# A change to a kernel

A Trainium2 kernel in Tile. Each change is traced through the code before it is run; then its result is given, and at the end why.

## The inputs

From the reference program:

~~~python
D_MODEL = 1024
BATCH = 1
SEQ = 256
DEPTH = 1
N_HEADS_ATT = 8
HEAD_DIM_ATT = 64
ATT_WIDTH = N_HEADS_ATT * HEAD_DIM_ATT
MOBA_BLOCK = 256
MOBA_TOPK = 3
MOBA_QCHUNK = 16
N_HEADS_RW = 8
HEAD_DIM_RW = 64
RW_WIDTH = N_HEADS_RW * HEAD_DIM_RW
DECAY_LORA = 64
ICLR_LORA = 64
VMIX_LORA = 32
RW_SHIFT_WIDTH = 3 * RW_WIDTH + DECAY_LORA + ICLR_LORA
IN_WIDTHS = (ATT_WIDTH, ATT_WIDTH, ATT_WIDTH, ATT_WIDTH, RW_SHIFT_WIDTH, RW_WIDTH, D_MODEL, D_MODEL)
D_IN = 4 * ATT_WIDTH + RW_SHIFT_WIDTH + RW_WIDTH + 2 * D_MODEL
RMS_EPS = 1e-6
GN_EPS = 64e-5
L2_EPS = 1e-12
NEG_INF = -1e30
kernel_name = "hybrid_moba_rwkv7_gated_block"
_drawn_inputs = setup_inputs
def setup_inputs(seed: int = 0) -> dict:
    key = jax.random.key(seed)
    ks = jax.random.split(key, 24)
    f32 = jnp.float32
    L, D, Lv = DEPTH, D_MODEL, DEPTH - 1
    def nrm(k, shape, scale):
        return jax.random.normal(k, shape, f32) * scale
    return {
        "x": nrm(ks[0], (BATCH, SEQ, D), 1.0),
        "norm_pre": 1.0 + nrm(ks[1], (L, D), 0.05),
        "norm_post": 1.0 + nrm(ks[2], (L, D), 0.05),
        "w_in": nrm(ks[3], (L, D, D_IN), D ** -0.5),
        "rw_mu": jax.random.uniform(ks[4], (L, RW_SHIFT_WIDTH), f32, 0.0, 1.0),
        "rw_w0": jax.random.uniform(ks[5], (L, RW_WIDTH), f32, -6.0, 0.5),
        "rw_w_up": nrm(ks[6], (L, DECAY_LORA, RW_WIDTH), 0.1 * DECAY_LORA ** -0.5),
        "rw_a0": nrm(ks[7], (L, RW_WIDTH), 0.5),
        "rw_a_up": nrm(ks[8], (L, ICLR_LORA, RW_WIDTH), 0.5 * ICLR_LORA ** -0.5),
        "rw_k_k": 0.85 + nrm(ks[9], (L, RW_WIDTH), 0.05),
        "rw_k_a": 1.0 + nrm(ks[10], (L, RW_WIDTH), 0.05),
        "rw_r_k": nrm(ks[11], (L, RW_WIDTH), 0.1),
        "rw_ln_g": 1.0 + nrm(ks[12], (L, RW_WIDTH), 0.05),
        "rw_ln_b": nrm(ks[13], (L, RW_WIDTH), 0.02),
        "rw_vmix_down": nrm(ks[14], (Lv, D, VMIX_LORA), D ** -0.5),
        "rw_vmix_mu": jax.random.uniform(ks[15], (Lv, VMIX_LORA), f32, 0.0, 1.0),
        "rw_vmix_up": nrm(ks[16], (Lv, VMIX_LORA, RW_WIDTH), 0.5 * VMIX_LORA ** -0.5),
        "rw_vmix0": nrm(ks[17], (Lv, RW_WIDTH), 0.5),
        "w_up_att": nrm(ks[18], (L, ATT_WIDTH, D), ATT_WIDTH ** -0.5),
        "w_up_rw": nrm(ks[19], (L, RW_WIDTH, D), RW_WIDTH ** -0.5),
        "w_out": nrm(ks[20], (L, D, D), D ** -0.5),
    }
def setup_inputs(seed=0):
    import zlib
    import numpy as np
    out = dict(_drawn_inputs(seed))
    spreads = {}
    factors = {'rw_w_up': 8.0, 'rw_ln_b': 4.428}
    for name, (base, spread) in spreads.items():
        noise = np.random.default_rng([zlib.crc32(name.encode()), seed]).standard_normal(out[name].shape)
        drawn = base * np.exp(spread * noise) if base else spread * noise
        out[name] = __import__('jax').numpy.asarray(drawn.astype(out[name].dtype))
    for name, factor in factors.items():
        out[name] = (out[name] * factor).astype(out[name].dtype)
    return out
~~~

## The kernel

This version passes the check below.

~~~python
from contextlib import ExitStack
import concourse.bass as bass
import concourse.tile as tile
from concourse import mybir
from concourse.masks import make_identity
from concourse._compat import with_exitstack
F32 = mybir.dt.float32
F32R = mybir.dt.float32r
I32 = mybir.dt.int32
AF = mybir.ActivationFunctionType
ALU = mybir.AluOpType
PSUM = bass.MemoryType.PSUM
DRAM = bass.MemoryType.DRAM
P = 128
T = 256
D = 1024
KD = D // P
NP = 4
C = 64
NCH = T // C
DECAY_SCALE = 0.6065306597126334
RMS_EPS = 1e-6
GN_EPS = 64e-5
BIG = 1e33
DMA_SLOTS, SUB_STEPS = 3, 2
LOOKAHEAD = 3
PV_NPRE, PV_MU, PV_W0, PV_A0, PV_KK, PV_KA, PV_RK, PV_LNG, PV_LNB = 0, 8, 21, 25, 29, 33, 37, 41, 45
PV_N = 49
@with_exitstack
def block_kernel(ctx: ExitStack, tc: tile.TileContext, x, wp, pv, lora, npost, out, dbg=None):
    nc = tc.nc
    const = ctx.enter_context(tc.tile_pool(name="const", bufs=1))
    wraw_p = ctx.enter_context(tc.tile_pool(name="wraw", bufs=4))
    whi_p = ctx.enter_context(tc.tile_pool(name="whi", bufs=3))
    wlo_p = ctx.enter_context(tc.tile_pool(name="wlo", bufs=3))
    tmp = ctx.enter_context(tc.tile_pool(name="tmp", bufs=2))
    ps_mm = ctx.enter_context(tc.tile_pool(name="ps_mm", bufs=3, space=PSUM))
    ps_sm = ctx.enter_context(tc.tile_pool(name="ps_sm", bufs=5, space=PSUM))
    dram = ctx.enter_context(tc.tile_pool(name="dscratch", bufs=1, space=DRAM))
    def mmps():
        return ps_mm.tile([P, 512], F32, name="mmps")
    def smps():
        return ps_sm.tile([P, 512], F32, name="smps")
    def ct(shape, name, dt=F32):
        return const.tile(shape, dt, name=name)
    def tt(shape, name, dt=F32, bufs=None):
        return tmp.tile(shape, dt, name=name, **({} if bufs is None else {"bufs": bufs}))
    def tg():
        return tmp.tile([P, T], F32, name="gen", bufs=10)
    def p4(ps):
        return ps[:, 0:NP * C].rearrange("p (q n) -> p q n", q=NP)
    nc.scalar.preload_act_table_set("sqrt_and_others")
    xt = [tt([P, D], "slot") for _ in range(2)]
    for i in range(2):
        nc.sync.dma_start(out=xt[i], in_=x[i * P:(i + 1) * P, :])
    pvt = ct([P, PV_N], "pvt")
    nc.scalar.dma_start(out=pvt, in_=pv)
    lor = ct([P, 512], "lor")
    def pvc(off, j):
        return pvt[:, off + j:off + j + 1]
    ident = ct([P, P], "ident")
    make_identity(nc, ident)
    eps_rms = ct([P, 1], "eps_rms")
    nc.gpsimd.memset(eps_rms, RMS_EPS)
    eps_gn = ct([P, 1], "eps_gn")
    nc.gpsimd.memset(eps_gn, GN_EPS)
    onesb = ct([P, P], "onesb")
    nc.gpsimd.memset(onesb, 0.0)
    nc.gpsimd.memset(onesb[0:64, 0:64], 1.0)
    nc.gpsimd.memset(onesb[64:128, 64:128], 1.0)
    cent = ct([P, 64], "cent")
    for h in range(2):
        nc.gpsimd.tensor_scalar(out=cent[64 * h:64 * h + 64, :], in0=ident[64 * h:64 * h + 64, 64 * h:64 * h + 64],
                                scalar1=1.0, scalar2=-1.0 / 64, op0=ALU.mult, op1=ALU.add)
    msk = ct([P, P], "msk")
    nc.gpsimd.memset(msk, 1.0)
    for h in range(2):
        nc.gpsimd.affine_select(out=msk[64 * h:64 * h + 64, 0:64], in_=msk[64 * h:64 * h + 64, 0:64], pattern=[[1, 64]],
                                compare_op=ALU.is_gt, fill=0.0, base=0, channel_multiplier=-1)
        nc.gpsimd.affine_select(out=msk[64 * h:64 * h + 64, 64:128], in_=msk[64 * h:64 * h + 64, 64:128], pattern=[[1, 64]],
                                compare_op=ALU.is_ge, fill=0.0, base=0, channel_multiplier=-1)
    rst = ct([P, T], "rst")
    nc.gpsimd.memset(rst, 1.0)
    nc.gpsimd.memset(rst.rearrange("p (c t) -> p c t", c=NCH)[:, :, 0:1], 0.0)
    dist = ct([P, T], "dist")
    nc.gpsimd.iota(dist, pattern=[[-1, T]], base=P, channel_multiplier=1, allow_small_or_imprecise_dtypes=True)
    nc.gpsimd.affine_select(out=dist, in_=dist, pattern=[[-1, T]], compare_op=ALU.is_ge, fill=BIG, base=P, channel_multiplier=1)
    qsc = ct([P, NP], "qsc")
    for h in range(8):
        nc.gpsimd.memset(qsc[64 * (h % 2):64 * (h % 2) + 64, h // 2:h // 2 + 1], -0.125 * 2.0 ** (h + 1))
    omu = ct([P, 13], "omu")
    nc.vector.tensor_scalar(out=omu, in0=pvt[:, PV_MU:PV_MU + 13], scalar1=-1.0, scalar2=1.0, op0=ALU.mult, op1=ALU.add)
    oka = ct([P, 4], "oka")
    nc.vector.tensor_scalar(out=oka, in0=pvt[:, PV_KA:PV_KA + 4], scalar1=-1.0, scalar2=1.0, op0=ALU.mult, op1=ALU.add)
    ready = []
    issued = [0]
    last_split = []
    def split_tiles(b):
        if b >= wp.shape[0] - 4:
            return last_split.pop(0)
        return whi_p.tile([P, 1024], F32R, name="whi"), wlo_p.tile([P, 1024], F32R, name="wlo")
    def wblock():
        while len(ready) < LOOKAHEAD and issued[0] < wp.shape[0]:
            raw = wraw_p.tile([P, 1024], F32, name="wraw")
            nc.sync.dma_start(out=raw, in_=wp[issued[0]])
            issued[0] += 1
            hi, lo = split_tiles(issued[0] - 1)
            n = 4 if issued[0] == 1 else 1
            for q in range(n):
                qs = slice(q * 1024 // n, (q + 1) * 1024 // n)
                nc.scalar.copy(out=hi[:, qs], in_=raw[:, qs])
                nc.vector.tensor_tensor(out=lo[:, qs], in0=raw[:, qs], in1=hi[:, qs], op=ALU.subtract)
            ready.append((hi, lo))
        return ready.pop(0)
    def mm3(o, lh, ll, rh, rl, first, last):
        nc.tensor.matmul(out=o, lhsT=lh, rhs=rh, start=first, stop=False)
        nc.tensor.matmul(out=o, lhsT=lh, rhs=rl, start=False, stop=False)
        nc.tensor.matmul(out=o, lhsT=ll, rhs=rh, start=False, stop=last)
    hh = ct([P, KD, T], "hh", F32R)
    hl = ct([P, KD, T], "hl", F32R)
    ss = ct([P, 4], "ss")
    rs = ct([P, 2], "rs")
    sq = [tt([P, NCH, P], "ar").rearrange("p a b -> p (a b)") for _ in range(2)]
    for i in range(2):
        nc.scalar.activation(out=sq[0], in_=xt[i][:, 0:512], func=AF.Square, accum_out=ss[:, 2 * i:2 * i + 1])
        nc.vector.scalar_tensor_tensor(out=sq[1], in0=xt[i][:, 512:D], scalar=1.0, in1=xt[i][:, 512:D], op0=ALU.mult, op1=ALU.mult,
                                       accum_out=ss[:, 2 * i + 1:2 * i + 2])
        nc.vector.tensor_tensor(out=rs[:, i:i + 1], in0=ss[:, 2 * i:2 * i + 1], in1=ss[:, 2 * i + 1:2 * i + 2], op=ALU.add)
        nc.scalar.activation(out=rs[:, i:i + 1], in_=rs[:, i:i + 1], func=AF.Sqrt, scale=1.0 / D, bias=eps_rms)
        nc.vector.reciprocal(out=rs[:, i:i + 1], in_=rs[:, i:i + 1])
    for j in range(0, KD, 2):
        cs_ = slice(j * P, (j + 2) * P)
        nc.scalar.activation(out=xt[0][:, cs_], in_=xt[0][:, cs_], func=AF.Copy if False else AF.Identity, scale=rs[:, 0:1])
        nc.vector.tensor_scalar(out=xt[1][:, cs_], in0=xt[1][:, cs_], scalar1=rs[:, 1:2], scalar2=None, op0=ALU.mult)
        for jj in (j, j + 1):
            ps = smps()
            for i in range(2):
                nc.tensor.transpose(out=ps[:, i * P:(i + 1) * P], in_=xt[i][:, jj * P:(jj + 1) * P], identity=ident)
            nc.scalar.activation(out=hh[:, jj, :], in_=ps[:, 0:T], func=AF.Identity, scale=pvc(PV_NPRE, jj))
            nc.vector.scalar_tensor_tensor(out=hl[:, jj, :], in0=ps[:, 0:T], scalar=pvc(PV_NPRE, jj), in1=hh[:, jj, :],
                                           op0=ALU.mult, op1=ALU.subtract)
    nc.scalar.dma_start(out=lor, in_=lora)
    def proj_tile():
        hi, lo = wblock()
        ps = mmps()
        for k in range(KD):
            mm3(ps[:, 0:T], hi[:, k * P:(k + 1) * P], lo[:, k * P:(k + 1) * P], hh[:, k, :], hl[:, k, :], k == 0, k == KD - 1)
        return ps[:, 0:T]
    def shift(ps, m, dst):
        nc.scalar.activation(out=dst, in_=ps, func=AF.Identity, scale=omu[:, m:m + 1])
        nc.vector.scalar_tensor_tensor(out=dst[:, 1:T], in0=ps[:, 0:T - 1], scalar=pvc(PV_MU, m), in1=dst[:, 1:T],
                                       op0=ALU.mult, op1=ALU.add)
    ARE = ct([P, NP, NCH, P], "ARE")
    ARO = ct([P, NP, NCH, P], "ARO")
    SCE = ct([P, NP, NCH, P], "SCE")
    SCO = ct([P, NP, NCH, P], "SCO")
    BK = ct([P, NP, NCH, 3 * C], "BK")
    BKt = ct([P, 3, 2, NP, C], "BKt")
    SVE = ct([P, NCH, NP, C], "SVE")
    SVO = ct([P, NCH, NP, C], "SVO")
    UVE = ct([P, NCH, NP, C], "UVE")
    UVO = ct([P, NCH, NP, C], "UVO")
    X64 = ct([P, NP, NCH, C], "X64")
    Gc = ct([P, NP, NCH, 1], "Gc")
    bonv = ct([P, NP, T], "bonv")
    gz = ct([P, NP, T], "gz")
    nc.gpsimd.memset(SVE[0:64, 0], 0.0)
    nc.gpsimd.memset(SVO[64:128, 0], 0.0)
    nc.gpsimd.memset(X64[32:64, :, :, 0:32], 0.0)
    nc.gpsimd.memset(X64[96:128, :, :, 0:32], 0.0)
    wda = ct([P, T], "wda")
    sgs, aas = [], []
    def c4(ap):
        return ap.rearrange("p (c t) -> p c t", c=NCH)
    def lora_phase():
        ps = proj_tile()
        shift(ps, 12, wda)
        nc.scalar.activation(out=wda[0:64, :], in_=wda[0:64, :], func=AF.Tanh)
        for p in range(NP):
            pl = smps()
            nc.tensor.matmul(out=pl[:, 0:T], lhsT=lor[0:64, p * P:(p + 1) * P], rhs=wda[0:64, :], start=True, stop=True)
            sg = tt([P, T], "sg", bufs=4)
            nc.scalar.activation(out=sg, in_=pl[:, 0:T], func=AF.Sigmoid, bias=pvc(PV_W0, p))
            pa = smps()
            nc.tensor.matmul(out=pa[:, 0:T], lhsT=lor[64:128, p * P:(p + 1) * P], rhs=wda[64:128, :], start=True, stop=True)
            aa = tt([P, T], "aa", bufs=4)
            nc.scalar.activation(out=aa, in_=pa[:, 0:T], func=AF.Sigmoid, bias=pvc(PV_A0, p))
            sgs.append(sg)
            aas.append(aa)
    ks, rs_, vs = [None] * NP, [None] * NP, [None] * NP
    def k_phase(p):
        ps = proj_tile()
        k = tt([P, T], "k")
        shift(ps, 4 + p, k)
        ks[p] = k
    def r_phase(p):
        ps = proj_tile()
        r = tt([P, T], "r")
        shift(ps, p, r)
        rs_[p] = r
    def v_phase(p):
        ps = proj_tile()
        v = tt([P, T], "v")
        shift(ps, 8 + p, v)
        vs[p] = v
    def pair_phase(p):
        cs = tg()
        nc.vector.tensor_tensor_scan(out=cs, data0=rst, data1=sgs[p], initial=0.0, op0=ALU.mult, op1=ALU.add)
        Gl = tt([P, NCH, C + 1], "Gl")
        nc.gpsimd.memset(Gl[:, :, 0:1], 1.0)
        nc.scalar.activation(out=Gl[:, :, 1:C + 1], in_=c4(cs), func=AF.Exp, scale=-DECAY_SCALE)
        nc.gpsimd.tensor_copy(out=Gc[:, p], in_=Gl[:, :, C:C + 1])
        gi = tg()
        nc.scalar.activation(out=gi, in_=cs, func=AF.Exp, scale=DECAY_SCALE)
        yield
        k2 = tg()
        nc.scalar.activation(out=k2, in_=ks[p], func=AF.Square, scale=pvc(PV_KK, p))
        pn = smps()
        nc.tensor.matmul(out=pn[:, 0:T], lhsT=onesb, rhs=k2, start=True, stop=True)
        rn = tg()
        nc.vector.tensor_scalar(out=rn, in0=pn[:, 0:T], scalar1=1e-24, scalar2=None, op0=ALU.max)
        nc.vector.reciprocal(out=rn, in_=rn)
        kap = tg()
        nc.scalar.activation(out=kap, in_=ks[p], func=AF.Identity, scale=pvc(PV_KK, p))
        km = tg()
        nc.scalar.activation(out=km, in_=aas[p], func=AF.Identity, scale=pvc(PV_KA, p), bias=oka[:, p:p + 1])
        nc.vector.tensor_tensor(out=km, in0=km, in1=ks[p], op=ALU.mult)
        yield
        ar = tt([P, NCH, P], "ar")
        nc.vector.scalar_tensor_tensor(out=ar[:, :, 0:C], in0=c4(kap), scalar=-1.0, in1=Gl[:, :, 0:C], op0=ALU.mult, op1=ALU.mult)
        nc.vector.tensor_tensor(out=ar[:, :, C:2 * C], in0=c4(rs_[p]), in1=Gl[:, :, 1:C + 1], op=ALU.mult)
        nc.sync.dma_start(out=ARE[0:64, p], in_=ar[0:64])
        nc.sync.dma_start(out=ARO[64:128, p], in_=ar[64:128])
        yield
        nc.vector.tensor_tensor(out=BK[:, p, :, C:2 * C], in0=c4(km), in1=c4(gi), op=ALU.mult)
        nc.vector.tensor_tensor(out=kap, in0=kap, in1=aas[p], op=ALU.mult)
        nc.vector.tensor_tensor(out=gi, in0=gi, in1=rn, op=ALU.mult)
        nc.vector.tensor_tensor(out=BK[:, p, :, 0:C], in0=c4(kap), in1=c4(gi), op=ALU.mult)
        nc.sync.dma_start(out=BK[64:128, p, :, 2 * C:3 * C], in_=BK[64:128, p, :, 0:C])
        yield
        rk = tg()
        nc.vector.scalar_tensor_tensor(out=rk, in0=rs_[p], scalar=pvc(PV_RK, p), in1=km, op0=ALU.mult, op1=ALU.mult)
        pb = smps()
        nc.tensor.matmul(out=pb[:, 0:T], lhsT=onesb, rhs=rk, start=True, stop=True)
        nc.vector.tensor_tensor(out=bonv[:, p, :], in0=pb[:, 0:T], in1=vs[p], op=ALU.mult)
        yield
        pvv = smps().rearrange("p (c n) -> p c n", c=8)
        for c in range(NCH):
            nc.tensor.matmul(out=pvv[64:128, c, :], lhsT=vs[p][0:64, c * C:(c + 1) * C], rhs=cent[0:64, :], start=True, stop=True)
            nc.tensor.matmul(out=pvv[0:64, c, :], lhsT=vs[p][64:128, c * C:(c + 1) * C], rhs=cent[64:128, :], start=True, stop=True)
        for sl, a, b in ((slice(64, 128), SVE, UVE), (slice(0, 64), SVO, UVO)):
            nc.scalar.copy(out=a[sl, :, p, :], in_=pvv[sl, 0:NCH, :])
            nc.sync.dma_start(out=b[sl, :, p, :], in_=a[sl, :, p, :])
        yield
        for h, kd, sct in ((0, ARE, SCE), (1, ARO, SCO)):
            bs = slice(64 * h, 64 * h + 64)
            kr = slice(64 - 64 * h, 128 - 64 * h)
            sc = smps().rearrange("p (c n) -> p c n", c=NCH)
            for c in range(NCH):
                nc.tensor.matmul(out=sc[:, c, :], lhsT=BK[bs, p, c, C * h:C * h + P], rhs=ar[bs, c, :], start=True, stop=True)
            nc.vector.tensor_tensor(out=sct[:, p], in0=sc, in1=msk.unsqueeze(1).broadcast_to([P, NCH, P]), op=ALU.mult)
            nc.sync.dma_start(out=kd[kr, p], in_=sct[kr, p])
            yield
    def bkt_phase(c):
        for h in range(2):
            sl = slice(64 * h, 64 * h + 64)
            ps = p4(smps())
            for p in range(NP):
                nc.tensor.transpose(out=ps[:, p, :], in_=BK[sl, p, c, C * h:C * h + P], identity=ident[sl, sl])
            nc.scalar.copy(out=BKt[:, c, h], in_=ps)
    def inverse_phase():
        dn = dram.tile([64, 32, 32], F32, name="dn")
        dx = dram.tile([64, 32, 32], F32, name="dx")
        dt_ = dram.tile([64, 32, 32], F32, name="dt")
        for q in range(4):
            o = 32 * (q % 2)
            nc.sync.dma_start(out=dn[16 * q:16 * q + 16].rearrange("b s t -> s b t"),
                              in_=[SCE, SCO][q // 2][32 * q:32 * q + 32, :, :, o:o + 32].rearrange("s p c t -> s (p c) t"))
        fl = tt([P, 32, 32], "slot")[0:64]
        nc.sync.dma_start(out=fl, in_=dn)
        tb = tt([P, 32, 32], "slot")[0:64]
        nc.gpsimd.memset(tb, 0.0)
        nc.gpsimd.memset(tb.rearrange("b s t -> b (s t)")[:, 0:1024:33], 1.0)
        for c in range(DMA_SLOTS):
            if c < NCH - 1:
                bkt_phase(c)
            yield
        for s in range(31):
            n = 31 - s
            pr = tg()[0:64, 0:n * (s + 1)].rearrange("b (t j) -> b t j", j=s + 1)
            nc.vector.tensor_tensor(out=pr, in0=fl[:, s, s + 1:32].unsqueeze(2).broadcast_to([64, n, s + 1]),
                                    in1=tb[:, s, 0:s + 1].unsqueeze(1).broadcast_to([64, n, s + 1]), op=ALU.mult)
            nc.vector.tensor_tensor(out=tb[:, s + 1:32, 0:s + 1], in0=tb[:, s + 1:32, 0:s + 1], in1=pr, op=ALU.add)
            if s % SUB_STEPS == SUB_STEPS - 1:
                yield
        xb = tt([P, 32, 32], "slot")[0:64]
        nc.scalar.copy(out=xb, in_=tb.rearrange("b t j -> b j t"))
        nc.scalar.dma_start(out=dx, in_=xb)
        nc.scalar.dma_start(out=dt_, in_=tb)
        for q in range(4):
            o = 32 * (q % 2)
            nc.scalar.dma_start(out=X64[32 * q:32 * q + 32, :, :, o:o + 32].rearrange("s p c t -> s (p c) t"),
                                in_=dx[16 * q:16 * q + 16].rearrange("b s t -> s b t"))
            if q % 2 == 0:
                nc.scalar.dma_start(out=X64[32 * q:32 * q + 32, :, :, 32:64].rearrange("s p c t -> s (p c) t"),
                                    in_=dt_[16 * q:16 * q + 16].rearrange("b s t -> s b t"))
        for _ in range(DMA_SLOTS):
            yield
        yps = smps().rearrange("p (q c n) -> p q c n", q=NP, c=NCH)
        for p in range(NP):
            for c in range(NCH):
                for r0 in (0, 64):
                    nc.tensor.matmul(out=yps[r0 + 32:r0 + 64, p, c, :], lhsT=[SCE, SCO][r0 // 64][r0:r0 + 32, p, c, 32:64], rhs=X64[r0:r0 + 32, p, c, 32:64],
                                     start=True, stop=True)
        ysb = tt([P, NP, NCH, 32], "ysb", bufs=1)
        nc.scalar.copy(out=ysb[32:64], in_=yps[32:64])
        nc.vector.tensor_copy(out=ysb[96:128], in_=yps[96:128])
        yield
        xps = smps().rearrange("p (q c n) -> p q c n", q=NP, c=NCH)
        for p in range(NP):
            for c in range(NCH):
                for r0 in (0, 64):
                    nc.tensor.matmul(out=xps[r0:r0 + 32, p, c, :], lhsT=ysb[r0 + 32:r0 + 64, p, c, :],
                                     rhs=X64[r0 + 32:r0 + 64, p, c, 32:64], start=True, stop=True)
        nc.scalar.copy(out=X64[0:32, :, :, 32:64], in_=xps[0:32])
        nc.vector.tensor_copy(out=X64[64:96, :, :, 32:64], in_=xps[64:96])
        yield
    EV = (slice(0, 64), ARE, SVE, UVE, SCE)
    OD = (slice(64, 128), ARO, SVO, UVO, SCO)
    def chunk_phase(c):
        w = p4(smps())
        for p in range(NP):
            for fs, AR, SV, UV, SC in (EV, OD):
                nc.tensor.matmul(out=w[fs, p, :], lhsT=AR[:, p, c, 0:C], rhs=SV[:, c, p, :], start=True, stop=True)
        wsb = p4(tg())
        nc.scalar.copy(out=wsb, in_=w)
        yield
        u = p4(smps())
        for p in range(NP):
            for fs, AR, SV, UV, SC in (EV, OD):
                nc.tensor.matmul(out=u[fs, p, :], lhsT=X64[fs, p, c, :], rhs=wsb[fs, p, :], start=True, stop=True)
        nc.scalar.copy(out=UVE[0:64, c], in_=u[0:64])
        nc.vector.tensor_copy(out=UVO[64:128, c], in_=u[64:128])
        yield
        if c < NCH - 1:
            s = p4(smps())
            for p in range(NP):
                for h, (fs, AR, SV, UV, SC) in enumerate((EV, OD)):
                    nc.tensor.matmul(out=s[fs, p, :], lhsT=BKt[:, c, h, p, :], rhs=UV[:, c, p, :], start=True, stop=True)
            for fs, AR, SV, UV, SC in (EV, OD):
                gc = Gc[fs, :, c, :].broadcast_to([64, NP, C])
                dst = SV[fs, c + 1]
                nc.vector.tensor_tensor(out=dst, in0=s[fs], in1=SV[fs, c], op=ALU.add)
                nc.vector.tensor_tensor(out=dst, in0=dst, in1=gc, op=ALU.mult)
        o = p4(smps())
        for p in range(NP):
            for fs, AR, SV, UV, SC in (EV, OD):
                nc.tensor.matmul(out=o[fs, p, :], lhsT=SV[:, c, p, :], rhs=AR[:, p, c, C:2 * C], start=True, stop=False)
                nc.tensor.matmul(out=o[fs, p, :], lhsT=UV[fs, c, p, :], rhs=SC[fs, p, c, C:2 * C], start=False, stop=True)
        osb, o2 = p4(tg()), p4(tg())
        nc.scalar.activation(out=o2, in_=o, func=AF.Square)
        nc.scalar.copy(out=osb, in_=o)
        tails.append((c, osb, o2))
        yield
    tails = []
    def norm_chunk(c, osb, o2):
        ts = slice(c * C, (c + 1) * C)
        vps = p4(smps())
        nc.tensor.matmul(out=vps, lhsT=onesb, rhs=o2, start=True, stop=True)
        rv = o2
        nc.scalar.activation(out=rv, in_=vps, func=AF.Sqrt, scale=1.0 / 64, bias=eps_gn)
        nc.vector.reciprocal(out=rv, in_=rv)
        nc.vector.tensor_tensor(out=osb, in0=osb, in1=rv, op=ALU.mult)
        nc.vector.tensor_tensor(out=osb, in0=osb, in1=gz[:, :, ts], op=ALU.mult)
        nc.vector.tensor_tensor(out=osb, in0=osb, in1=bonv[:, :, ts], op=ALU.add)
        split(osb, yb[0][:, :, ts], yb[1][:, :, ts])
    def norm_phase():
        while tails:
            norm_chunk(*tails.pop(0))
            yield
    qT = ct([P, NP, T], "qT")
    kT = ct([P, NP, T], "kT")
    vtk = ct([P, 2, 512], "vtk")
    yah = ct([P, NP, T], "yah", F32R)
    yal = ct([P, NP, T], "yal", F32R)
    def av_phase():
        pa = [mmps(), mmps()]
        for b in range(4):
            hi, lo = wblock()
            for i in range(2):
                for kk in range(2):
                    k = 2 * b + kk
                    ts = slice(i * P, (i + 1) * P)
                    wsl = slice(kk * 512, (kk + 1) * 512)
                    mm = [(hh, hi), (hl, hi), (hh, lo)]
                    for n, (a, w) in enumerate(mm):
                        nc.tensor.matmul(out=pa[i], lhsT=a[:, k, ts], rhs=w[:, wsl], start=(k == 0 and n == 0), stop=(k == KD - 1 and n == 2))
            if b < 3:
                yield
        for i in range(2):
            nc.scalar.copy(out=vtk[:, i, :], in_=pa[i])
        yield
    att_o = {}
    lgs, pts = {}, {}
    def att_scores(h):
        p, sl = h // 2, slice(64 * (h % 2), 64 * (h % 2) + 64)
        s = smps()
        nc.tensor.matmul(out=s[:, 0:P], lhsT=qT[sl, p, 0:P], rhs=kT[sl, p, 0:P], start=True, stop=True)
        nc.tensor.matmul(out=s[:, P:P + T], lhsT=qT[sl, p, P:T], rhs=kT[sl, p, :], start=True, stop=True)
        lg = tt([P, 384], "lg")
        mn = tt([P, 2], "mn", bufs=3)
        nc.vector.tensor_tensor_reduce(out=lg[:, 0:P], in0=s[:, 0:P], in1=dist[:, P:T], scale=1.0, scalar=3e38,
                                       op0=ALU.add, op1=ALU.min, accum_out=mn[:, 0:1])
        nc.vector.tensor_tensor_reduce(out=lg[:, P:P + T], in0=s[:, P:P + T], in1=dist, scale=1.0, scalar=3e38,
                                       op0=ALU.add, op1=ALU.min, accum_out=mn[:, 1:2])
        sl_ = 2.0 ** -(h + 1)
        nc.gpsimd.tensor_scalar(out=mn, in0=mn, scalar1=sl_, scalar2=None, op0=ALU.mult)
        l = tt([P, 2], "l", bufs=3)
        nc.scalar.activation(out=lg[:, 0:P], in_=lg[:, 0:P], func=AF.Exp, scale=-sl_, bias=mn[:, 0:1], accum_out=l[:, 0:1])
        nc.scalar.activation(out=lg[:, P:P + T], in_=lg[:, P:P + T], func=AF.Exp, scale=-sl_, bias=mn[:, 1:2], accum_out=l[:, 1:2])
        nc.vector.reciprocal(out=l, in_=l)
        nc.vector.tensor_scalar(out=lg[:, 0:P], in0=lg[:, 0:P], scalar1=l[:, 0:1], scalar2=None, op0=ALU.mult)
        nc.vector.tensor_scalar(out=lg[:, P:P + T], in0=lg[:, P:P + T], scalar1=l[:, 1:2], scalar2=None, op0=ALU.mult)
        lgs[h] = lg
    def att_transpose(h):
        tp = smps()
        for b in range(3):
            nc.tensor.transpose(out=tp[:, b * P:(b + 1) * P], in_=lgs[h][:, b * P:(b + 1) * P], identity=ident)
        pts[h] = tt([P, 384], "pt")
        nc.scalar.copy(out=pts[h], in_=tp[:, 0:384])
    def att_values(h):
        p, sl = h // 2, slice(64 * (h % 2), 64 * (h % 2) + 64)
        pt = pts[h]
        if h % 2 == 0:
            att_o[p] = smps()
        o = att_o[p]
        nc.tensor.matmul(out=o[sl, 0:T], lhsT=vtk[:, 0, h * 64:(h + 1) * 64], rhs=pt[:, 0:T], start=True, stop=False)
        nc.tensor.matmul(out=o[sl, P:T], lhsT=vtk[:, 1, h * 64:(h + 1) * 64], rhs=pt[:, T:384], start=False, stop=True)
        if h % 2 == 1:
            att_o[p] = tt([P, T], "sg", bufs=4)
            nc.scalar.copy(out=att_o[p], in_=o[:, 0:T])
    def att_phase():
        for h in range(10):
            if h < 8:
                att_scores(h)
            if 1 <= h < 9:
                att_transpose(h - 1)
            if h >= 2:
                att_values(h - 2)
            yield
    def silu(ps, sg):
        nc.scalar.activation(out=sg, in_=ps, func=AF.Sigmoid)
        nc.vector.tensor_tensor(out=sg, in0=ps, in1=sg, op=ALU.mult)
        return sg
    def split(src, hi, lo):
        nc.scalar.copy(out=hi, in_=src)
        nc.vector.tensor_tensor(out=lo, in0=src, in1=hi, op=ALU.subtract)
    uac = []
    yb, us = [], []
    def gate(dst):
        nc.scalar.activation(out=dst, in_=proj_tile(), func=AF.Sigmoid)
    def up_pair(j0, yh, yl, done):
        hi, lo = wblock()
        for j in range(2):
            ps = mmps()[:, 0:T]
            for k in range(NP):
                ws = slice((j * NP + k) * P, (j * NP + k + 1) * P)
                mm3(ps, hi[:, ws], lo[:, ws], yh[:, k, :], yl[:, k, :], k == 0, k == NP - 1)
            done(j0 + j, ps)
    def ua(j):
        return uac[j // NP][:, j % NP, :]
    grw = []
    def up_att_done(j, ps):
        nc.vector.tensor_tensor(out=ua(j), in0=ps, in1=ua(j), op=ALU.mult)
    def up_rw_done(j, ps):
        g = grw[0][:, j, :]
        nc.vector.tensor_tensor(out=g, in0=ps, in1=g, op=ALU.mult)
        nc.vector.tensor_tensor(out=g, in0=g, in1=ua(j), op=ALU.add)
        split(g, us[0][:, j, :], us[1][:, j, :])
    class Lane:
        def __init__(self):
            self.gens = []
        def step(self):
            n = 0
            while self.gens:
                g, rate = self.gens[0]
                if n >= rate:
                    return
                try:
                    next(g)
                    n += 1
                except StopIteration:
                    self.gens.pop(0)
        def drain(self):
            while self.gens:
                self.step()
    rw, att = Lane(), Lane()
    def main():
        lora_phase()
        yield
        for p in range(NP):
            k_phase(p)
            yield
            r_phase(p)
            yield
            v_phase(p)
            rw.gens.append((pair_phase(p), 2))
            yield
        rw.gens += [(inverse_phase(), 1)] + [(chunk_phase(c), 1) for c in range(NCH)] + [(norm_phase(), 1)]
        yield from av_phase()
        for p in range(NP):
            ps = proj_tile()
            nc.scalar.activation(out=qT[:, p, :], in_=ps, func=AF.Identity, scale=qsc[:, p:p + 1])
            yield
            ps = proj_tile()
            nc.scalar.copy(out=kT[:, p, :], in_=ps)
            if p == 0:
                att.gens.append((att_phase(), 1))
            yield
        for p in range(NP):
            at = att_o[p]
            nc.vector.tensor_tensor(out=at, in0=at, in1=silu(proj_tile(), tg()), op=ALU.mult)
            split(at, yah[:, p, :], yal[:, p, :])
            yield
        for p in range(NP):
            z = silu(proj_tile(), tg())
            nc.scalar.activation(out=gz[:, p, :], in_=z, func=AF.Identity, scale=pvc(PV_LNG, p))
            nc.vector.scalar_tensor_tensor(out=bonv[:, p, :], in0=bonv[:, p, :], scalar=pvc(PV_LNB, p), in1=z, op0=ALU.add, op1=ALU.mult)
            yield
        att.drain()
        yb.extend([tt([P, NP, T], "slot", F32R) for _ in range(2)])
        uac.extend([ct([P, NP, T], "qT"), ct([P, NP, T], "kT")])
        for j in range(0, KD, 2):
            for n in range(2):
                gate(ua(j + n))
                yield
            up_pair(j, yah, yal, up_att_done)
            yield
        grw.append(ct([P, 3, NCH, T], "BK").rearrange("p a c t -> p (a c) t"))
        for j in range(KD):
            gate(grw[0][:, j, :])
            yield
        rw.drain()
        us.extend([ct([P, KD, T], "ARE", F32R), ct([P, KD, T], "ARO", F32R)])
        for j in range(0, KD, 2):
            up_pair(j, yb[0], yb[1], up_rw_done)
            yield
    for _ in main():
        for lane in (rw, att):
            lane.step()
    uh, ul = us
    res = [ct([P, D], "SVE"), ct([P, D], "SVO")]
    for i in range(2):
        nc.sync.dma_start(out=res[i], in_=x[i * P:(i + 1) * P, :])
    npo = ct([P, D], "X64")
    nc.gpsimd.dma_start(out=npo, in_=npost.partition_broadcast(P))
    yall = ct([P, 2, D], "SCE")
    lt = [ct([P, 2, D], n, F32R) for n in ("hh", "hl", "SCO")] + [ct([P, 1, D], n, F32R) for n in ("qT", "kT")]
    last_split.extend([(lt[0][:, 0], lt[2][:, 0]), (lt[0][:, 1], lt[2][:, 1]), (lt[1][:, 0], lt[3][:, 0]), (lt[1][:, 1], lt[4][:, 0])])
    sso = ct([P, 2, 3], "sso")
    def out_mm(ps, b, hi, lo, i, c0, n):
        ts = slice(i * P, (i + 1) * P)
        for kk in range(2):
            k = 2 * b + kk
            wsl = slice(kk * 512 + c0, kk * 512 + c0 + n)
            for m, (a, w) in enumerate([(uh, hi), (ul, hi), (uh, lo)]):
                nc.tensor.matmul(out=ps, lhsT=a[:, k, ts], rhs=w[:, wsl], start=(k == 0 and m == 0), stop=(k == KD - 1 and m == 2))
    def collect(ps, i, c0, n, s):
        junk = tt([P, 512], "ar")[:, 0:n]
        nc.scalar.activation(out=junk, in_=ps, func=AF.Square, accum_out=sso[:, i, s:s + 1])
        nc.vector.tensor_tensor(out=yall[:, i, c0:c0 + n], in0=ps, in1=npo[:, c0:c0 + n], op=ALU.mult)
    def finish(i, parts):
        r = tt([P, 1], "rfin")
        nc.vector.tensor_reduce(out=r, in_=sso[:, i, 0:parts], op=ALU.add, axis=mybir.AxisListType.X)
        nc.scalar.activation(out=r, in_=r, func=AF.Sqrt, scale=1.0 / D, bias=eps_rms)
        nc.vector.reciprocal(out=r, in_=r)
        for n in range(2):
            cs_ = slice(n * 512, (n + 1) * 512)
            nc.vector.scalar_tensor_tensor(out=yall[:, i, cs_], in0=yall[:, i, cs_], scalar=r, in1=res[i][:, cs_], op0=ALU.mult, op1=ALU.add)
            (nc.sync if n == 0 else nc.scalar).dma_start(out=out[i * P:(i + 1) * P, cs_], in_=yall[:, i, cs_])
    py = [mmps(), mmps()]
    for b in range(4):
        hi, lo = wblock()
        for i in range(2):
            out_mm(py[i], b, hi, lo, i, 0, 512)
    for i in range(2):
        collect(py[i], i, 0, 512, 0)
    blocks = [wblock() for _ in range(4)]
    ps = mmps()
    for b in range(4):
        out_mm(ps, b, *blocks[b], 0, 0, 512)
    collect(ps, 0, 512, 512, 1)
    finish(0, 2)
    for q in range(2):
        ps = mmps()[:, 0:T]
        for b in range(4):
            out_mm(ps, b, *blocks[b], 1, q * T, T)
        collect(ps, 1, 512 + q * T, T, 1 + q)
    finish(1, 3)
    if dbg is not None:
        dbg(nc, locals())
def pack(inputs):
    import numpy as np
    a = {k: np.asarray(v) for k, v in inputs.items()}
    w = a["w_in"][0].reshape(KD, P, -1)
    feat = lambda c0: w[:, :, c0:c0 + P].transpose(1, 0, 2).reshape(P, 1024)
    wide = lambda m, c0, b: m[2 * b:2 * b + 2, :, c0:c0 + 512].transpose(1, 0, 2).reshape(P, 1024)
    blocks = [feat(2048 + 1536)]
    for p in range(NP):
        for c0 in (2048 + 512, 2048, 2048 + 1024):
            blocks.append(feat(c0 + p * P))
    blocks += [wide(w, 1024, b) for b in range(4)]
    for p in range(NP):
        for c0 in (0, 512):
            blocks.append(feat(c0 + p * P))
    for c0 in (1536, 3712):
        for p in range(NP):
            blocks.append(feat(c0 + p * P))
    ups = []
    for n in ("w_up_att", "w_up_rw"):
        u = a[n][0].reshape(NP, P, KD, P)
        ups.append([u[:, :, j:j + 2].transpose(1, 2, 0, 3).reshape(P, 1024) for j in range(0, KD, 2)])
    for j in range(0, KD, 2):
        blocks += [feat(4224 + (j + n) * P) for n in range(2)]
        blocks.append(ups[0][j // 2])
    blocks += [feat(5248 + j * P) for j in range(KD)] + ups[1]
    wo = a["w_out"][0].reshape(KD, P, D)
    blocks += [wide(wo, n * 512, b) for n in range(2) for b in range(4)]
    wp = np.stack(blocks)
    cols = [a[n][0].reshape(-1, P) for n in ("norm_pre", "rw_mu", "rw_w0", "rw_a0", "rw_k_k", "rw_k_a", "rw_r_k", "rw_ln_g", "rw_ln_b")]
    pv = np.concatenate(cols, axis=0).T
    return {
        "x": a["x"][0],
        "wp": wp,
        "pv": np.ascontiguousarray(pv),
        "lora": np.concatenate([a["rw_w_up"][0], a["rw_a_up"][0]], axis=0),
        "npost": a["norm_post"][0],
    }
def kernel(**inputs):
    import concourse.bacc as _bacc
    from concourse.bass_utils import run_bass_kernel_spmd as _run
    nc = _bacc.Bacc("TRN2", target_bir_lowering=False, num_devices=1)
    arrays, args = {}, []
    for name, a in pack(inputs).items():
        arrays[f"in_{name}_dram"] = a
        args.append(nc.dram_tensor(f"in_{name}_dram", a.shape, mybir.dt.from_np(a.dtype), kind="ExternalInput").ap())
    out = nc.dram_tensor("out_0_dram", (T, D), F32, kind="ExternalOutput").ap()
    with tile.TileContext(nc) as tc:
        block_kernel(tc, *args, out)
    r = _run(nc, [arrays], core_ids=[0])
    return r.results[0]["out_0_dram"].reshape(1, T, D)
~~~

## The check

Each version is built for the chip and then run in the instruction-level simulator with its race detector on. The run must end, and the outputs must be finite and agree with the reference within bounds. A version can fail by a data race, a semaphore race, a deadlock, NaN or inf, wrong values, a read of memory that it has not written, or a refusal by the build. The simulator fills memory that was never written with NaN and refuses most reads of bytes that still belong to an earlier tile. Tile gives a tile its slot at its first write; tiles of one tag take their slots in the order in which the code first writes them, while other ready work may be reordered; a deadlock over slots is found when the kernel is built.

## Change 1, to the kernel above

~~~diff
--- before.py
+++ after.py
@@ -22,7 +22,7 @@
 RMS_EPS = 1e-6
 GN_EPS = 64e-5
 BIG = 1e33
-DMA_SLOTS, SUB_STEPS = 3, 2
+DMA_SLOTS, SUB_STEPS = 2, 3
 LOOKAHEAD = 3
 PV_NPRE, PV_MU, PV_W0, PV_A0, PV_KK, PV_KA, PV_RK, PV_LNG, PV_LNB = 0, 8, 21, 25, 29, 33, 37, 41, 45
 PV_N = 49
@@ -504,7 +504,7 @@
             r_phase(p)
             yield
             v_phase(p)
-            rw.gens.append((pair_phase(p), 2))
+            rw.gens.append((pair_phase(p), 4))
             yield
         rw.gens += [(inverse_phase(), 1)] + [(chunk_phase(c), 1) for c in range(NCH)] + [(norm_phase(), 1)]
         yield from av_phase()
~~~

### Trace

1. Hunks in order.
 - Hunk 1: `DMA_SLOTS, SUB_STEPS = 2, 3`. `DMA_SLOTS` bounds two loops in `inverse_phase`: the one that calls `bkt_phase(c)` and the plain yield loop. `SUB_STEPS` sets how often the substitution loop yields. Buffers involved: `BKt`, `BK`, the tag "slot", `smps` banks.
 - Hunk 2: the rate of `pair_phase(p)` in the lane `rw` goes from 2 to 4. It touches the emission order of the pair code against the projections (tags "gen", "ar", "Gl", "k", "r", "v", and `smps`), and with it when the rest of the lane `rw` runs.

2. Substitution yields. `if s % SUB_STEPS == SUB_STEPS - 1` is true at s = 2, 5, ..., 29, which is 10 yields; before it was s = 1, 3, ..., 29, which is 15. The body does not read `SUB_STEPS`. At s=0, n=31 and `pr` has 31 columns; at s=15, 16*16 = 256 columns, exactly T; at s=30, 31. The arithmetic is unchanged, so this constant only moves emission points.

3. Second use of `DMA_SLOTS`: `for _ in range(DMA_SLOTS): yield` after the loads of `X64`. Could the `yps` matmuls run before the DMAs land? The DMAs write `X64[32 * q:32 * q + 32, ...]` and the matmuls read `rhs=X64[r0:r0 + 32, p, c, 32:64]`. Tile traces the read after the write and places the semaphore; the yields carry no synchronisation. This closes.

4. First use of `DMA_SLOTS`:
 `for c in range(DMA_SLOTS): if c < NCH - 1: bkt_phase(c)`.
 NCH = 256/64 = 4, so the condition allows c = 0, 1, 2. Old trips: c=0, 1, 2, all three called. New trips: c=0 called, c=1 called, loop ends. `bkt_phase(2)` is not called here. Is it called anywhere else? The only other mention is its `def`; `chunk_phase`, `main` and the lanes do not call it.

5. Who writes `BKt`? It is `ct([P, 3, 2, NP, C], "BKt")`, and the only write is `nc.scalar.copy(out=BKt[:, c, h], in_=ps)` in `bkt_phase`. With c in {0, 1}, `BKt[:, 0]` and `BKt[:, 1]` are filled for h = 0, 1. `BKt[:, 2]`, 2*4*64 fp32 = 2048 bytes per partition, has no writer. No memset covers it: the memsets after the declarations name `SVE`, `SVO` and `X64`.

6. Who reads it? `chunk_phase(c)` under `if c < NCH - 1` does `lhsT=BKt[:, c, h, p, :]`. c=0 and c=1 read filled slices. c=2 also passes the test 2 < 3 and reads `BKt[:, 2, h, p, :]` for p = 0..3, h = 0, 1: eight matmuls with never-written weights. c=3 skips the block. Could another tile have left data there? The tag "BKt" is used once and sits in `const`, with `bufs=1`, held for the whole kernel, so no tile shares the slot; the bytes are the simulator's NaN fill.

7. Does the read matter downstream? The products go to `s`, then `dst = SV[fs, c + 1]` takes `s[fs]` plus `SV[fs, c]`, times `gc`. So, if the read were let through, `SVE[0:64, 3]` and `SVO[64:128, 3]` would become NaN, and chunk 3 would feed them into `w` and `o`, then through `norm_chunk` into the last 64 tokens. Nothing masks this. It is reached on every schedule.

8. Pair rate 4. `pair_phase` yields 8 times (six, then one per head). Pair 0 runs 4 steps after `v_phase(0)`, 4 after `k_phase(1)`, and ends after `r_phase(1)`, before pair 1 is appended. Inputs: `ks[p]`, `rs_[p]`, `vs[p]` are emitted before the generator is queued, and `sgs`, `aas` come from `lora_phase`. Seven "gen" tiles (cs, gi, k2, rn, kap, km, rk) fit in ten slots. No use before assignment.

9. Lane timing against later tiles. Pair 3 finishes over the last loop yield and the first yield of `av_phase`; `inverse_phase` starts at the second. It has 2+10+2+1+1 = 16 steps: 3 in `av_phase`, 8 in q/k, 4 in the gate loop, 1 in the z loop. `xb` is emitted well before `yb` takes "slot". The chunks need 12 steps: 3 in the remaining z loop, 9 among the 12 up yields, so `norm_phase` starts after `yb.extend`, with `gz` and `bonv` complete. The reuse of `BK` by `grw` comes after all `BK` reads, and "ARE" after `rw.drain()`. Closes.

10. Weighing. Hunk 2 and `SUB_STEPS` only move emission. `DMA_SLOTS = 2` removes the sole producer of `BKt[:, 2]`, while chunk 2 still consumes it. The first fault met is that read of never-written memory; a NaN in the output would be its consequence if the read were let through. The forecast is a failure as an unwritten read, with a NaN report as the nearest alternative.

Verdict before the run: it reads memory that it has not written, or goes out of bounds (chance of passing: 2 in 100).

### Result

The version read memory that it had not written, or went out of bounds.

~~~text
RuntimeError: Attempt to read data for sbuf tensor BKt_199 (id: 32) accessed memory that's uninitialized
~~~

## Trying a fix

Steps 4 to 6 found this fault. The tensor `BKt_199 (id: 32)` is the tile that step 5 leaves without a writer in `BKt[:, 2]`, because `DMA_SLOTS = 2` also ends the `bkt_phase` calls at c = 1. The repair counts calls by `NCH - 1` and only yields by `DMA_SLOTS`.

~~~diff
--- before.py
+++ after.py
@@ -282,8 +282,8 @@
         nc.gpsimd.memset(tb, 0.0)
         nc.gpsimd.memset(tb.rearrange("b s t -> b (s t)")[:, 0:1024:33], 1.0)
-        for c in range(DMA_SLOTS):
-            if c < NCH - 1:
-                bkt_phase(c)
-            yield
+        for c in range(NCH - 1):
+            bkt_phase(c)
+            if c < DMA_SLOTS:
+                yield
         for s in range(31):
             n = 31 - s
~~~

All three slices of `BKt` are now written before any chunk is emitted, and the two yields stay, so `inverse_phase` keeps 16 steps. `bkt_phase(2)` adds two short-lived `smps` tiles to the third step, with five slots and each copied out at once. `norm_phase` still starts after `yb.extend`. The "gen" order gains no tile among the chunks' held ones. The remaining risk is a race from the moved emission that the unwritten read hid, or a slot deadlock from the added `bkt_phase(2)`. Chance of passing: 88 in 100.

The patched version passed the check.

The pass confirms that `BKt[:, 2]` is written before `chunk_phase(2)` reads it, and no second fault showed; the patched version was not run on a chip. The patch cures the fault and keeps all three changed values. It gives up only the spread of one call per slot, since `bkt_phase(2)` now shares a step with the first substitutions. By the code, a loop over all three calls after the slot yields would write the same slices; it was not run. No hunk was tested alone.

## Why change 1 failed

The deciding rule, that a read needs a prior write, comes from the message; the missing write comes from the code. Before the change `DMA_SLOTS` was 3, no less than `NCH - 1`, and only that protected the consumer, whose own bound never mentions the constant. `DMA_SLOTS` looks like a pacing knob but also bounds work.

A chip would be harmed too (not run): whatever SBUF held would serve as weights, enter `SVE[0:64, 3]` and `SVO[64:128, 3]`, and spoil the last 64 tokens.

The trace in hindsight. The forecast was right, and by the true cause. Step 4 decided it by counting the loop trips against `NCH - 1`; steps 5 and 6 confirmed a sole writer and a live reader at c = 2. The first run settles that the uninitialized read is met before any NaN report, and it stopped there. The patched version keeps `DMA_SLOTS = 2`, `SUB_STEPS = 3` and the pair rate of 4, so its pass agrees, for these values together, with how steps 3, 8 and 9 closed the doubts on pacing.

To carry over. When a pacing constant is changed, check whether the loop it bounds also does indexed work, and count the slices written against the slices the consumer's own bound still reads.
